# A change to a kernel

A Trainium2 kernel in Tile for eight cores. Each change is traced through the code before it is run; then its result is given, and at the end why.

## The inputs

From the reference program:

~~~python
D_MODEL = 1024
BATCH = 1
SEQ = 1024
DEPTH = 1
A_GROUPS = 4
A_GROUP_CH = 128
A_CHUNK = 128
A_WIDTH = A_GROUPS * A_GROUP_CH
B_HEADS = 4
B_HEAD_DIM = 128
B_CONV = 4
B_CHUNK = 64
B_WIDTH = B_HEADS * B_HEAD_DIM
C_PATTERNS = ((128, 1), (512, 4), (2048, 16))
C_GROUPS = 3
C_HEADS = 4
C_HEAD_DIM = 128
C_BLOCK = 128
C_WIDTH = C_HEADS * C_HEAD_DIM
C_QK_W = C_GROUPS * C_WIDTH
REL_BUCKETS = 32
REL_MAX_DIST = 2048
N_BRANCH = 3
BRANCH_W = 512
N_IN = 2 * A_WIDTH + 4 * B_WIDTH + 2 * B_HEADS + 2 * C_QK_W + C_WIDTH + N_BRANCH * D_MODEL
MOE_GROUPS = 4
MOE_EXPERTS_PER_GROUP = 8
MOE_EXPERTS = MOE_GROUPS * MOE_EXPERTS_PER_GROUP
MOE_TOPK = 2
MOE_FF = 512
MOE_BLOCK = 128
EPS = 1e-6
kernel_name = 'hybrid_gated_parallel_mixers_hier_moe'
~~~

The reference program's inputs, by name, type and shape, before any split over the cores:

~~~text
x: bfloat16 [1, 1024, 1024]
norm_mix_g: bfloat16 [1, 1024]
w_in: bfloat16 [1, 1024, 9736]
a_ln_g: bfloat16 [1, 512]
a_ln_b: bfloat16 [1, 512]
a_w_s: bfloat16 [1, 4, 128, 128]
a_b_s: bfloat16 [1, 4, 128]
b_conv_w: bfloat16 [1, 4, 1536]
b_a_log: bfloat16 [1, 4]
b_dt_bias: bfloat16 [1, 4]
b_norm_g: bfloat16 [1, 128]
rel_bias: bfloat16 [32, 12]
w_branch: bfloat16 [1, 3, 512, 1024]
w_out: bfloat16 [1, 1024, 1024]
norm_ffn_g: bfloat16 [1, 1024]
w_group: bfloat16 [1, 1024, 4]
w_expert: bfloat16 [1, 1024, 32]
w1: bfloat16 [1, 32, 1024, 512]
w3: bfloat16 [1, 32, 1024, 512]
w2: bfloat16 [1, 32, 512, 1024]
final_norm_g: bfloat16 [1024]
~~~

## The kernel

This version passes the check below. Parts that the changes do not touch are left out, as marked.

~~~python
import math
import ml_dtypes
import numpy as np
import concourse.bass as bass
from concourse import mybir
F = mybir.dt.float32
BF = mybir.dt.bfloat16
H = mybir.dt.float16
FR = mybir.dt.float32r
A = mybir.ActivationFunctionType
OP = mybir.AluOpType
AX = mybir.AxisListType
RG = [list(range(8))]
NEG = -30000.0
BIG = 1.0e30
def input_shard_spec():
    r8 = ("core_a", "core_b", "hbm")
    return {
        "w1": (None, r8, None, None),
        "w3": (None, r8, None, None),
        "w2": (None, r8, None, None),
    }
def _bucket(dist):
    n = np.maximum(dist, 0)
    large = 16 + (np.log(np.maximum(n, 1) / 16) / math.log(2048 / 16) * 16).astype(np.int32)
    large = np.minimum(large, 31)
    return np.where(n < 16, n, large).astype(np.int32)
# ... lines 28 to 49 left out
def _consts():
    i = np.arange(128)
    same = (i[:, None] // 64) == (i[None, :] // 64)
    ident = np.eye(128)
# ... lines 54 to 59 left out
    rows = [
# ... lines 61 to 63 left out
        np.tile(i[None, :] + 1, (128, 1)),
# ... lines 65 to 73 left out
NCON = 11
RB0 = 60 * 1024
RC0 = RB0 + 76 * 1024
NBYTES = {F: 4, BF: 2, H: 2, FR: 4, mybir.dt.int32: 4}
class Region:
    def __init__(self, pool, base):
        self.pool, self.top, self.tags = pool, base, {}
    def reserve(self, key, size, bufs=1):
        self.tags[key] = [self.top, size, bufs, 0]
        self.top += size * bufs
    def tile(self, shape, dt, name=None, tag=None, bufs=1, size=None):
        n = NBYTES[dt]
        for d in shape[1:]:
            n *= d
        key = tag or name
        if key not in self.tags:
            slot = (max(n, size or 0) + 63) // 64 * 64
            self.tags[key] = [self.top, slot, bufs, 0]
            self.top += slot * bufs
        ent = self.tags[key]
        base, slot, bufs, cnt = ent
        assert n <= slot, (name, n, slot)
        ent[3] += 1
        return self.pool.tile(shape, dt, name=name, tag="%s_%d" % (key, cnt), offset=base + cnt % bufs * slot)
NC0 = 4
(C_ID, C_TRI, C_ONE, C_IOTA) = range(4)
(C_U, C_SAME, C_MT, C_MP, C_ST, C_BD, C_LEQ) = range(7)
def kernel(tc, ins, outs):
    nc = tc.nc
    V, S, G, T, Y = nc.vector, nc.scalar, nc.gpsimd, nc.tensor, nc.sync
# ... lines 104 to 130 left out
    scr = nc.dram_tensor("bias_scr", [4, 128, 640], BF)
    def mm(o, l, r, start=True, stop=True, chk=False):
        return T.matmul(o, l, r, start=start, stop=stop, skip_group_check=chk)
    def rsqrt_col(dst, src, eps):
        G.tensor_scalar(dst, src, eps, None, OP.add)
        n = dst.shape[0]
        G.tensor_tensor(dst, dst, neghalf[:n, 0:1].to_broadcast(list(dst.shape)), OP.pow)
    from contextlib import ExitStack
    with ExitStack() as es:
        p0 = es.enter_context(tc.sbuf_pool(name="p0", bufs=1))
        ps = [es.enter_context(tc.psum_pool(name="ps", bufs=1))]
        def pj(shape=(128, 512), dt=F, name="pj"):
            return ps[0].tile(list(shape), dt, tag="pj", bufs=3, name=name)
        def sm(shape=(128, 512), dt=F, name="sm"):
            return ps[0].tile(list(shape), dt, tag="sm", bufs=3, name=name)
        def ga(shape=(128, 512), dt=F, name="ga"):
            return ps[0].tile(list(shape), dt, tag="ga", bufs=2, name=name)
        pm_ = es.enter_context(tc.sbuf_pool(name="pm", bufs=1))
        pA = Region(pm_, 0)
        hc = pA.tile([128, 8, 1024], H, tag="hc", name="hc")
        p1 = Region(pm_, RB0)
        pc = Region(pm_, RC0)
# ... lines 153 to 157 left out
        xB = [p1.tile([128, 1024], BF, name="xB%d" % n, tag="s%d" % n) for n in range(4)]
        for n in range(4):
            Y.dma_start(out=xB[n][:], in_=x[bass.ds(pp * 512 + n * 128, 128), :])
        identb = p0.tile([128, 128], BF, name="identb")
        S.dma_start(out=identb[:], in_=idb_d[:])
        xh = p1.tile([16, 1024], BF, tag="sa2", name="xh")
        S.dma_start(out=xh[:], in_=x[bass.ds(spid % 2 * 496, 16), :])
        con = p0.tile([128, NC0, 128], F, name="con")
        Y.dma_start(out=con[:, 0, :], in_=con_d[:][:, 0, :])
        gm = p0.tile([128, 8], BF, name="gm")
        Y.dma_start(out=gm[:], in_=ins["norm_mix_g"][0].rearrange("(k p) -> p k", p=128))
        per = p0.tile([128, 4], F, name="per")
        Y.dma_start(out=per[:], in_=per_d[:][bass.ds(pid, 1)].rearrange("o a b -> (o a) b"))
        cnm = p1.tile([128, NCON - NC0, 128], F, name="cnm")
        wB = p1.tile([128, 4, 8, 128], BF, tag="wB", name="wB")
        wBv = w_in[:, 1024:3072].rearrange("(k p) (j h c) -> p j k h c", p=128, j=4, h=4)
        wba8 = p1.tile([128, 8, 8], BF, name="wba8")
        def load_wB(j):
            Y.dma_start(
                out=wB[:, j], in_=wBv[:, j, :, bass.ds(hh, 1), :].rearrange("p k o c -> p k (o c)")
            )
# ... lines 179 to 181 left out
        cwb = p1.tile([128, 3, 4], BF, name="cwb")
        cwv = ins["b_conv_w"][0].rearrange("q (j h c) -> c j h q", j=3, h=4)
        def load_cw(j):
            Y.dma_start(out=cwb[:, j, :], in_=cwv[:, j, bass.ds(hh, 1), :].rearrange("c o q -> c (o q)"))
# ... lines 186 to 188 left out
        load_cw(2)
        Y.dma_start(out=cnm[:], in_=con_d[:][:, NC0:NCON, :])
        sc8 = p0.tile([128, 2, 4], BF, name="sc8")
        Y.dma_start(out=sc8[:, 0, :], in_=ins["b_a_log"][0:1, :].to_broadcast([128, 4]))
        Y.dma_start(out=sc8[:, 1, :], in_=ins["b_dt_bias"][0:1, :].to_broadcast([128, 4]))
        load_wB(3)
        Y.dma_start(out=con[:, 1:NC0, :], in_=con_d[:][:, 1:NC0, :])
        ngb = p0.tile([128, 1], BF, name="ngb")
        Y.dma_start(out=ngb[:], in_=ins["b_norm_g"][0].rearrange("(p o) -> p o", o=1))
        wCa = pA.tile([128, 4, 8, 128], BF, tag="wst", bufs=4, name="wCa")
        wCb = pA.tile([128, 4, 8, 128], BF, tag="wst", bufs=4, name="wCb")
        wvu = [pA.tile([128, 8, 512], BF, tag="wst", bufs=4, name="wvu%d" % q) for q in range(2)]
        wC = [wCa[:, j] for j in range(4)] + [wCb[:, j] for j in range(3)]
        wCq = w_in[:, 3080:6152].rearrange("(k p) (g h c) -> p g k h c", p=128, g=6, h=4)
        wCv = w_in[:, 6152:6664].rearrange("(k p) (h c) -> p k h c", p=128, h=4)
        for q, c0 in enumerate((512, 0)):
            lastw = Y.dma_start(out=wvu[q][:], in_=w_in[:, c0:c0 + 512].rearrange("(k p) c -> p k c", p=128))
        def load_wC():
          nonlocal lastw
          grd0 = p0.tile([1, 16], H, name="grd0")
          with tc.issue_after(lastw.ins):
            lastw = Y.dma_start(out=grd0[:], in_=ohn[0:1, 0, 0:16])
          with tc.issue_after(lastw.ins):
           for j in range(6):
            Y.dma_start(out=wC[j], in_=wCq[:, j, :, bass.ds(hh, 1), :].rearrange("p k o c -> p k (o c)"))
           Y.dma_start(out=wC[6], in_=wCv[:, :, bass.ds(hh, 1), :].rearrange("p k o c -> p k (o c)"))
        yd = [nc.dram_tensor("yd%d" % q, [1152, 512], BF) for q in range(2)]
        hd = nc.dram_tensor("h2_all", [1024, 1024], BF)
        rbb = pc.tile([32, 12], BF, name="rbb")
        Y.dma_start(out=rbb[:], in_=ins["rel_bias"][:, :])
        btab = pc.tile([33, 4, 640], BF, tag="lg", bufs=2, name="btab", size=5632)
        Y.dma_start(out=btab[:].rearrange("p a c -> p (a c)"), in_=bt_d[:][bass.ds(pp, 1)].rearrange("o a b -> (o a) b"))
        neghalf = p0.tile([128, 1], F, name="neghalf")
        V.memset(neghalf[:], -0.5)
        epst = p0.tile([128, 1], F, name="epst")
        V.memset(epst[:], 4e-6)
        ident = con[:, C_ID, :]
        gmf = p0.tile([128, 8], F, name="gmf")
        V.tensor_copy(gmf[:], gm[:])
        onesf = p0.tile([128, 128], F, name="onesf")
        G.memset(onesf[:], 1.0)
        onesr = p0.tile([128, 128], FR, name="onesr")
# ... lines 231 to 233 left out
        hi = p1.tile([128, 8, 528], BF, tag="hi", name="hi")
        lo = p1.tile([128, 8, 528], BF, tag="lo", name="lo")
        ss5 = p0.tile([128, 5], F, name="ss5")
        V.memset(ss5[:], 1.0)
        jnk = [p1.tile([128, 1024], BF, name="jnk%d" % q, tag="sq", bufs=2) for q in range(2)]
        pxt = [t(shape=(128, 2, 512), dt=BF, name="pxt") for t in (pj, pj, pj, sm)]
        def stat(n):
            if n % 2:
                V.tensor_tensor_reduce(
                    out=jnk[1][:], in0=xB[n][:], in1=xB[n][:], scale=1.0 / 1024, scalar=0.0,
                    op0=OP.mult, op1=OP.add, accum_out=ss5[:, n:n + 1],
                )
            else:
                S.activation(jnk[0][:], xB[n][:], A.Square, scale=1.0 / 32, accum_out=ss5[:, n:n + 1])
# ... lines 248 to 265 left out
        rs5 = p0.tile([128, 5], F, name="rs5")
        G.tensor_tensor(rs5[:], ss5[:], neghalf[:, 0:1].to_broadcast([128, 5]), OP.pow)
        ssh = p0.tile([16, 1], F, name="ssh")
# ... lines 269 to 272 left out
        rsb = p1.tile([128, 528], F, name="rsb")
# ... lines 274 to 277 left out
        ohi = pc.tile([128, 8, 128], BF, name="ohi")
        olo = pc.tile([128, 8, 128], BF, name="olo")
        ohn = pc.tile([128, 8, 128], H, name="ohn")
# ... lines 281 to 286 left out
        phs = p1.tile([128, 8, 16], F, tag="xh", name="phs")
# ... lines 288 to 290 left out
        rso = p0.tile([128, 2], F, name="rso")
# ... lines 292 to 301 left out
        cw = p1.tile([128, 3, 4], F, name="cw")
        with tc.issue_after(anc.ins):
            V.tensor_copy(cw[:, 0:2], cwb[:, 0:2])
        wba = p1.tile([128, 8, 2], BF, name="wba")
# ... lines 306 to 310 left out
        ab = p0.tile([128, 2], F, name="ab")
# ... lines 312 to 314 left out
        silu2 = p1.tile([128, 3, 512], F, name="silu2")
        zs = p1.tile([128, 512], F, name="zs")
        def b_proj(js, ps_):
            prs_ = [ps_(name="pr") for j in js]
            for k in range(8):
                for j, pr in zip(js, prs_):
                    mm(pr[:], wB[:, j, k, :], hi[:, k, 16:528], k == 0, False)
                    mm(pr[:], wB[:, j, k, :], lo[:, k, 16:528], False, k == 7)
            return prs_
        def b_conv(j, pr):
# ... lines 325 to 328 left out
            raw = p1.tile([128, 528], F, tag="raw", bufs=2, name="raw")
# ... lines 330 to 335 left out
            acc = p1.tile([128, 512], F, tag="acc", bufs=2, name="acc")
# ... lines 337 to 341 left out
            th = p1.tile([128, 512], F, tag="th", bufs=2, name="th")
# ... lines 343 to 353 left out
        pbs = p1.tile([128, 4, 2], F, name="pbs")
        V.tensor_tensor(pbs[:], pba[:], rs5[:, 0:4].unsqueeze(2).to_broadcast([128, 4, 2]), OP.mult)
        sp = p1.tile([128, 4], F, name="sp")
        S.activation(sp[:], pbs[:, :, 1], A.Softplus, bias=ab[:, 1:2])
        ea = p1.tile([128, 1], F, name="ea")
        S.activation(ea[:], ab[:, 0:1], A.Exp)
        gg = p1.tile([128, 4], F, name="gg")
        V.tensor_scalar(gg[:], sp[:], ea[:], -1.0, OP.mult, OP.mult)
        be = p1.tile([128, 4], F, name="be")
# ... lines 363 to 367 left out
        for j in (1, 0):
            sq = p1.tile([128, 512], FR, tag="sq", bufs=2, name="sq")
# ... lines 370 to 372 left out
            rts[j] = p1.tile([128, 512], F, tag="rt", bufs=2, name="rt")
# ... lines 374 to 380 left out
        def blk(ap, n):
            return ap[:, n * 128:(n + 1) * 128]
# ... lines 383 to 385 left out
        gc = p1.tile([128, 4], F, name="gc")
        V.tensor_copy(gc[:], pgc[:, 0, :])
        ed = p1.tile([128, 4], F, name="ed")
        V.tensor_tensor(ed[:], pgc[:, 1, :], gc[:], OP.subtract)
        S.activation(ed[:], ed[:], A.Exp)
        egc = p1.tile([128, 4], F, name="egc")
# ... lines 392 to 395 left out
        DT = p1.tile([128, 512], F, tag="raw", bufs=2, name="DT")
        DN = p1.tile([128, 512], F, tag="raw", bufs=2, name="DN")
# ... lines 398 to 402 left out
        qd = p1.tile([128, 512], F, tag="sa2", name="qd")
# ... lines 404 to 408 left out
        egl = p1.tile([128, 8], F, name="egl")
# ... lines 410 to 413 left out
        bm = p1.tile([128, 512], F, tag="th", bufs=2, name="bm")
# ... lines 415 to 423 left out
        L = p1.tile([128, 512], F, tag="s0", name="L")
        for n in range(4):
            lastL = V.scalar_tensor_tensor(blk(L, n), blk(pkk, n), be[:, n:n + 1], blk(DN, n), OP.mult, OP.mult)
        LT = p1.tile([128, 512], F, tag="s1", name="LT")
# ... lines 428 to 432 left out
        at = p1.tile([128, 512], F, tag="th", bufs=2, name="at")
        V.scalar_tensor_tensor(at[:], pkq[:], 128.0 ** -0.5, DT[:], OP.mult, OP.mult)
        def v4(ap):
            return ap.rearrange("p (n c) -> p n c", n=4)
        bdb = cnm[:, C_BD:C_BD + 1, :].to_broadcast([128, 4, 128])
        id4 = con[:, C_ID:C_ID + 1, :].to_broadcast([128, 4, 128])
        X = p1.tile([128, 512], H, tag="s2", name="X")
        XT = p1.tile([128, 512], H, tag="s3", name="XT")
        V.tensor_tensor(v4(X[:]), v4(L[:]), bdb, OP.mult)
        V.tensor_tensor(v4(XT[:]), v4(LT[:]), bdb, OP.mult)
        NN = p1.tile([128, 512], H, name="NN")
        G.tensor_tensor(NN[:], L[:], X[:], OP.subtract)
        R = p1.tile([128, 512], H, tag="acc", bufs=2, name="R")
        V.tensor_tensor(v4(R[:]), id4, v4(XT[:]), OP.subtract)
        def sqmm(l, r, name):
            p = sm(name=name)
            for n in range(4):
                mm(blk(p, n), blk(l, n), blk(r, n))
            return p
        def h16(tag, name):
            return p1.tile([128, 512], H, tag=tag, bufs=2, name=name)
        Xp, XTp = X, XT
        for rnd in range(3):
# ... lines 456 to 463 left out
            Rn = p1.tile([128, 512], H, tag="acc", bufs=2, name="Rn")
            V.tensor_tensor(Rn[:], R[:], prr[:], OP.add)
            R = Rn
# ... lines 467 to 470 left out
        QT = h16("XTn", "QT")
        S.activation(QT[:], pq1[:], A.Copy)
        pq0 = sqmm(R, NN, "pq0")
        Q = h16("Xn", "Q")
# ... lines 475 to 478 left out
        ZT = h16("Xn", "ZT")
# ... lines 480 to 487 left out
        th = p1.tile([128, 512], F, tag="sq", bufs=2, name="thz")
# ... lines 489 to 492 left out
        ng = p1.tile([128, 1], F, name="ng")
# ... lines 494 to 501 left out
        big1 = p1.tile([128, 2, 4, 256], F, tag="hi", name="big1")
        big2 = p1.tile([128, 2, 4, 256], F, tag="lo", name="big2")
        big3 = p1.tile([128, 2, 8, 128], F, tag="wB", name="big3")
# ... lines 505 to 507 left out
        bh = p1.tile([128, 4], F, name="bh")
        V.tensor_scalar(bh[:], be[:], 0.5, None, OP.mult)
        bg = p1.tile([128, 4], F, name="bg")
        V.tensor_tensor(bg[:], be[:], egc[:], OP.mult)
        for n in range(4):
            S.activation(rhs[:, n, 0:128], blk(pvt, n), A.Copy, scale=bh[:, n:n + 1])
            S.activation(rhs[:, n, 128:256], blk(pkt, n), A.Copy, scale=bg[:, n:n + 1])
            for c in range(2):
                V.tensor_scalar(kd[:, 2 * n + c, :], blk(pkt, n), ed[:, n:n + 1], per[:, 2 + c:3 + c], OP.mult, OP.mult)
        def pairs(lhs, rhs_, out_):
            for half in range(2):
                py = sm((128, 2, 256), name="py")
                for q in range(2):
                    n = half * 2 + q
                    mm(py[:, q, :], blk(lhs, n), rhs_[:, n, :])
                out_(slice(half * 2, half * 2 + 2), py)
        rh16 = p1.tile([128, 4, 256], H, tag="rt", bufs=2, name="rh16")
        yy16 = p1.tile([128, 4, 256], H, tag="rt", bufs=2, name="yy16")
        V.tensor_copy(rh16[:, 0:2], rhs[:, 0:2])
        G.tensor_copy(rh16[:, 2:4], rhs[:, 2:4])
        def to16(hs, py):
            (S.activation(yy16[:, hs, :], py[:], A.Copy) if hs.start else V.tensor_copy(yy16[:, hs, :], py[:]))
        def first(hs, py):
            V.tensor_copy(ya_[:, hs, :], py[:])
            G.tensor_tensor(y0[:, hs, :], rhs[:, hs, :], ya_[:, hs, :], OP.subtract)
        def resid(hs, py):
            V.tensor_tensor(rh16[:, hs, :], y0[:, hs, :], py[:], OP.subtract)
        def correct(hs, py):
            V.tensor_tensor(ya_[:, hs, :], ya_[:, hs, :], py[:], OP.add)
# ... lines 537 to 553 left out
        st = p1.tile([128, 9, 128], F, tag="silu2", name="st")
        gp = p1.tile([128, 8, 128], F, tag="hi", name="gp")
        gq = p1.tile([128, 512], F, tag="raw", bufs=2, name="gq")
# ... lines 557 to 573 left out
        for c in range(1, 8):
            mm(pgq[:, c * 64:(c + 1) * 64], gp[:, c, :], qd[:, c * 64:(c + 1) * 64])
        S.activation(gq[:, 64:512], pgq[:, 64:512], A.Copy)
        po = sm(name="po")
        for n in range(4):
            mm(blk(po, n), ya_[:, n, 0:128], blk(at, n), n == 0, False)
        for c in range(1, 8):
            mm(po[:, c * 64:(c + 1) * 64], st[:, c, :], qd[:, c * 64:(c + 1) * 64], False, False)
        stsc = V.tensor_scalar(
            st[:, 0, :], sall[:, bass.ds(vh * 2, 1), :].rearrange("p o f -> p (o f)"), s1c, None, OP.mult
        )
        pomm = mm(po[:], st[:, 0, :], gq[:], False, True)
        osb = p1.tile([128, 512], F, tag="acc", bufs=2, name="osb")
        S.activation(osb[:], po[:], A.Copy)
        sq = p1.tile([128, 512], FR, tag="sq", bufs=2, name="sqo")
        V.tensor_tensor(sq[:], osb[:], osb[:], OP.mult)
# ... lines 590 to 592 left out
        rt = p1.tile([128, 512], F, tag="raw", bufs=2, name="rto")
        eps6 = p0.tile([128, 1], F, name="eps6")
        V.memset(eps6[:], 1e-6)
        S.activation(rt[:], pn[:], A.Ln, scale=1.0 / 128, bias=eps6[:])
        S.activation(rt[:], rt[:], A.Exp, scale=-0.5)
        V.tensor_tensor(osb[:], osb[:], rt[:], OP.mult)
        ysnd = p1.tile([128, 4, 2, 256], H, tag="wB", name="ysnd")
        for s_ in range(2):
            S.activation(ysnd[:, :, s_, 0:128], v4(osb[:]), A.Copy)
            V.tensor_tensor(ysnd[:, :, s_, 128:256], v4(osb[:]), ysnd[:, :, s_, 0:128], OP.subtract)
        yrb = p0.tile([128, 8, 256], H, name="yrb")
        with tc.collective(replica_groups=RG, shared_outs=[yrb[:]], sems=1) as cc:
            (rv,) = cc.sems
            inc = cc.remote_dma_broadcast_einops(
                yrb[:], ysnd[:].rearrange("p h s f -> p (h s) f"), remote_sem=rv, rearrange="R p S f -> S p R f"
            )
            cc.wait_inc(rv, inc, acquire=[yrb[:]])
        lng = pc.tile([128, 2, 512], BF, name="lng")
        Y.dma_start(out=lng[:, 0, :], in_=ins["a_ln_g"][0:1, :].to_broadcast([128, 512]))
        Y.dma_start(out=lng[:, 1, :], in_=ins["a_ln_b"][0:1, :].to_broadcast([128, 512]))
        wsb = pc.tile([128, 4, 128], BF, name="wsb")
        Y.dma_start(out=wsb[:], in_=ins["a_w_s"][0].rearrange("g t s -> t g s"))
        bsb = pc.tile([128, 4], BF, name="bsb")
        Y.dma_start(out=bsb[:], in_=ins["a_b_s"][0].rearrange("g t -> t g"))
        hcv = hc[:].rearrange("p (h s) (k i q) -> p s h k i q", s=2, k=8, q=2)
        tq = tpid % 2
        def toks(k, other, s0=0, s1=2, h0=0, h1=4):
            q_ = (1 - tq) if other else tq
            return hcv[:, s0:s1, h0:h1, k, :, bass.ds(q_, 1)].rearrange("p s h i o -> p s h (i o)")
        rbf = pc.tile([33, 3], BF, name="rbf")
        V.memset(rbf[:], 1.0)
        with tc.issue_after(lastL.ins):
          V.tensor_copy(
            rbf[:32, :], rbb[:].rearrange("b (g h) -> b g h", g=3)[:, :, bass.ds(vh, 1)].rearrange("b g o -> b (g o)")
        )
        brow = pc.tile([128, 4, 640], BF, tag="lg", bufs=2, name="brow")
        for a, g in ((0, 0), (1, 0), (2, 1), (3, 2)):
            for c0, c1 in ((0, 512), (512, 640)):
                pb_ = ga((128, c1 - c0), name="pb_")
                mm(pb_[:], rbf[:, g:g + 1].to_broadcast([33, 128]), btab[:, a, c0:c1])
                S.activation(brow[:, a, c0:c1], pb_[:], A.Copy)
        S.dma_start(out=scr[:, :, :].rearrange("a p c -> p a c"), in_=brow[:])
        bias = pc.tile([128, 1408], BF, name="bias")
# ... lines 636 to 638 left out
        qTc = pc.tile([128, 3, 512], BF, name="qTc")
        kTc = pc.tile([128, 2048], BF, name="kTc")
        kofs = (0, 1024, 1536)
        for g in range(3):
            pq = pj(name="pq")
            for k in range(8):
                mm(pq[:], wC[g][:, k, :], toks(k, 0), k == 0, k == 7)
            S.activation(qTc[:, g, :], pq[:], A.Copy, scale=128.0 ** -0.5)
            for half in range(2 if g == 0 else 1):
                pk2 = pj(name="pk2")
                for k in range(8):
                    mm(pk2[:], wC[3 + g][:, k, :], toks(k, half), k == 0, k == 7)
                S.activation(kTc[:, kofs[g] + half * 512:kofs[g] + (half + 1) * 512], pk2[:], A.Copy)
        vt = pc.tile([128, 8, 128], BF, name="vt")
        vT = pc.tile([128, 2, 512], BF, name="vT")
        for o_ in range(2):
            pv = pj(name="pv")
            for k in range(8):
                mm(pv[:], wC[6][:, k, :], toks(k, o_), k == 0, k == 7)
            S.activation(vT[:, o_, :], pv[:], A.Copy)
        pvt8 = pj((128, 8, 128), BF, name="pvt8")
        for n in range(8):
            T.transpose(pvt8[:, n, :], vT[:, n // 4, n % 4 * 128:n % 4 * 128 + 128], identb[:])
        S.activation(vt[:], pvt8[:], A.Copy)
        ycs = p0.tile([128, 8, 64], BF, name="ycs")
        def att_logits(b):
# ... lines 665 to 678 left out
            lg = pc.tile([128, 1408], F, tag="lg", bufs=2, name="lg")
            mx = pc.tile([128, 4], F, tag="mx", bufs=2, name="mx")
# ... lines 681 to 692 left out
        def att_soft(b, m0, m1, w0, w1_, w2_, lg, mx, secs):
            nm = pc.tile([128, 1], F, tag="nm", bufs=2, name="nm")
            V.tensor_reduce(nm[:], mx[:], AX.X, OP.max)
            V.tensor_scalar(nm[:], nm[:], -1.0, None, OP.mult)
            P = pc.tile([128, 1408], BF, tag="P", bufs=2, name="P")
            dn = pc.tile([128, 4], F, tag="dn", bufs=2, name="dn")
            for si, (o0, wd, pin) in enumerate(secs):
                S.activation(P[:, o0:o0 + wd], lg[:, o0:o0 + wd], A.Exp, bias=nm[:], accum_out=dn[:, si:si + 1])
            rd = pc.tile([128, 1], F, tag="rd", bufs=2, name="rd")
            V.tensor_reduce(rd[:], dn[:], AX.X, OP.add)
            V.reciprocal(rd[:], rd[:])
            Pn = pc.tile([128, 6, 128], BF, tag="Pn", bufs=2, name="Pn")
# ... lines 705 to 708 left out
            V.tensor_scalar(Pf[:, 512:512 + w0], P[:, 512 - w0:512], rd[:], None, OP.mult)
            return m0, Pn
        def att_out(b, m0, Pn):
            slots = [(m, m) for m in range(b + 1)] + [(4 + m - m0, 4 + m) for m in range(m0, b + 1)]
            ptp = pj((128, 6, 128), BF, name="ptp")
            PT = pc.tile([128, 6, 128], BF, tag="PT", bufs=2, name="PT")
            for sl, _ in slots:
                T.transpose(ptp[:, sl, :], Pn[:, sl, :], identb[:])
            V.tensor_copy(PT[:, 0:b + 1, :], ptp[:, 0:b + 1, :])
            S.activation(PT[:, 4:4 + b + 1 - m0, :], ptp[:, 4:4 + b + 1 - m0, :], A.Copy)
            pyc = pj((128, 128), name="pyc")
            for i_, (sl, vtile) in enumerate(slots):
                mm(pyc[:], vt[:, vtile, :], PT[:, sl, :], i_ == 0, i_ == len(slots) - 1)
            ydst = ycs[:].rearrange("p (h s) f -> p s h f", s=2)[:, b // 2, b * 2 % 4:b * 2 % 4 + 2, :]
            S.activation(ydst, pyc[:].rearrange("p (d c) -> p d c", d=2), A.Copy)
        st_ = att_soft(0, *att_logits(0))
        for b in range(4):
            with ExitStack() as eb:
                if b >= 1:
                    eb.enter_context(tc.issue_after(stsc.ins))
                nx = att_logits(b + 1) if b < 3 else None
                att_out(b, *st_)
                if nx:
                    st_ = att_soft(b + 1, *nx)
        ycr = p0.tile([128, 8, 64], BF, name="ycr")
        with tc.collective(replica_groups=RG, shared_outs=[ycr[:]], sems=1, stream="c") as cc:
            (rv,) = cc.sems
            inc = cc.remote_dma_broadcast_einops(ycr[:], ycs[:], remote_sem=rv, rearrange="R p S f -> S p R f")
            cc.wait_inc(rv, inc, acquire=[ycr[:]])
        def lo_pass(p, lhs, src, k0, last):
            for q in range(4):
                mm(p, lhs[:, k0 + q, :], src[:, q, :], False, last and q == 3)
        def own_proj(c0, name, w=None):
            p = ga(name=name)
            for k in range(8):
                mm(p[:], ohi[:, k, :], w[:, k, :], k == 0, False)
            for q in range(2):
                lo_pass(p[:], olo, w[:, 4 * q:4 * q + 4, :], 4 * q, q == 1)
            return p
        bsf = pc.tile([128, 4], F, name="bsf")
        with tc.issue_after(lastL.ins):
            V.tensor_copy(bsf[:], bsb[:])
        pws = ga((128, 4, 128), BF, name="pws")
        for g in range(4):
            T.transpose(pws[:, g, :], wsb[:, g, :], identb[:])
        wsT = pc.tile([128, 4, 128], F, name="wsT")
        V.tensor_tensor(wsT[:], pws[:], cnm[:, C_LEQ:C_LEQ + 1, :].to_broadcast([128, 4, 128]), OP.mult)
        pvv = own_proj(512, "pvv", wvu[0])
        vv = pc.tile([128, 512], F, name="vv")
        S.activation(vv[:], pvv[:], A.Gelu_apprx_tanh, scale=rso[:, 0:1])
        puu = own_proj(0, "puu", wvu[1])
        uu = pc.tile([128, 512], F, name="uu")
        S.activation(uu[:], puu[:], A.Gelu_apprx_tanh, scale=rso[:, 0:1])
        bst = pc.tile([128, 6], F, name="bst")
        V.bn_stats(bst[:], vv[:])
        mv = pc.tile([128, 2], F, name="mv")
        V.bn_aggr(mv[:], bst[:])
        rsv = pc.tile([128, 1], F, name="rsv")
        rsqrt_col(rsv[:], mv[:, 1:2], 1e-6)
        V.tensor_scalar(vv[:], vv[:], mv[:, 0:1], rsv[:], OP.subtract, OP.mult)
        V.tensor_tensor(vv[:], vv[:], lng[:, 0, :], OP.mult)
        V.tensor_tensor(vv[:], vv[:], lng[:, 1, :], OP.add)
        psv = ga((128, 4, 128), name="psv")
        for g in range(4):
            mm(psv[:, g, :], wsT[:, g, :], vv[:, g * 128:(g + 1) * 128])
        for g in range(4):
            gs = slice(g * 128, (g + 1) * 128)
            V.scalar_tensor_tensor(uu[:, gs], psv[:, g, :], bsf[:, g:g + 1], uu[:, gs], OP.add, OP.mult)
        pya = ga((128, 4, 128), name="pya")
        for g in range(4):
            T.transpose(pya[:, g, :], uu[:, g * 128:(g + 1) * 128], ident)
        yah = p0.tile([128, 4, 128], H, name="yah")
        yal = p0.tile([128, 4, 128], H, name="yal")
        S.activation(yah[:], pya[:], A.Copy)
        V.tensor_tensor(yal[:], pya[:], yah[:], OP.subtract)
        gt = pA.tile([128, 3, 1024], F, tag="gt", name="gt")
        zt = p0.tile([128, 256], BF, name="zt")
        G.memset(zt[:], 0.0)
        for q in range(2):
            Y.dma_start(
                out=yd[q][:, :].rearrange("(p k) f -> p (k f)", p=128).rearrange("p (k f) -> p k f", f=256),
                in_=zt[:].unsqueeze(1).to_broadcast([128, 18, 256]),
            )
        pw = Region(pm_, RB0)
        hcx = Region(pm_, 0)
        w1s, w3s, w2s = [None] * 4, [None] * 4, [None] * 4
        for t_, nm_, e_ in (
            (w1s, "w1", 0), (w3s, "w3", 0), (w1s, "w1", 1), (w3s, "w3", 1), (w2s, "w2", 0), (w2s, "w2", 1),
            (w1s, "w1", 2), (w3s, "w3", 2), (w2s, "w2", 2), (w1s, "w1", 3), (w3s, "w3", 3), (w2s, "w2", 3),
        ):
            t_[e_] = (hcx if e_ == 0 and nm_ != "w2" else pw).tile(
                [128, 4, 1024] if nm_ == "w2" else [128, 8, 512], BF, name="%ss%d" % (nm_, e_)
            )
        def ew(t, src):
            return Y.dma_start(out=t[:], in_=src.rearrange("(k p) c -> p k c", p=128))
        lastd = None
        def after(fn):
            nonlocal lastd
            if lastd is None:
                lastd = fn()
                return
            with tc.issue_after(lastd.ins):
                lastd = fn()
        def ld_e(t, nm, e):
            return lambda: ew(t[e], ins[nm][0, e])
        wgt = [None] * 6
        def ld_g(j):
            def f():
                wgt[j] = pA.tile([128, 8, 512], BF, tag="wst", bufs=4, name="wg%d" % j)
                return ew(wgt[j], w_in[:, 6664 + j * 512:7176 + j * 512])
            return f
        def ld_wbr(b):
            def f():
                wbrt[b] = pA.tile([128, 4, 1024], BF, tag="wst", bufs=4, name="wbr%d" % b)
                return ew(wbrt[b], ins["w_branch"][0, b])
            return f
        wbrt = [None, None, None]
        after(ld_g(0))
        after(ld_g(1))
        after(ld_e(w1s, "w1", 0))
        after(ld_e(w3s, "w3", 0))
        after(ld_g(2))
        after(ld_g(3))
        after(ld_e(w1s, "w1", 1))
        after(ld_g(4))
        after(ld_e(w3s, "w3", 1))
        after(ld_g(5))
        after(ld_wbr(0))
        after(ld_e(w2s, "w2", 0))
        after(ld_wbr(2))
        after(ld_wbr(1))
        for j in range(6):
            ge = ExitStack()
            if j >= 3:
                ge.enter_context(tc.issue_after(pomm.ins))
            pg = own_proj(6664 + j * 512, "pg", wgt[j])
            ge.close()
            S.activation(gt[:, j // 2, (j % 2) * 512:(j % 2 + 1) * 512], pg[:], A.Tanh, scale=rso[:, 1:2])
        wbrA = wbrt[0]
        for hf in range(2):
            cs = slice(hf * 512, (hf + 1) * 512)
            bra = ga(name="bra")
            for k in range(4):
                mm(bra[:], yah[:, k, :], wbrA[:, k, cs], k == 0, False)
            lo_pass(bra[:], yal, wbrA[:, :, cs], 0, True)
            V.scalar_tensor_tensor(gt[:, 0, cs], gt[:, 0, cs], 1.0, bra[:], OP.add, OP.mult)
        pl = Region(pm_, pw.top)
        gfb = pl.tile([128, 1024], BF, name="gfb")
        gob = pl.tile([128, 1024], BF, name="gob")
        wr = pl.tile([128, 8, 36], BF, name="wr")
        xo = pl.tile([128, 1024], BF, name="xo")
        rc = pl.tile([128, 8, 4, 3], H, name="rc")
        c2 = p0.tile([128, 2], F, name="c2")
        Y.dma_start(out=c2[:], in_=c2_d[:])
        gfc = p0.tile([128, 8], BF, name="gfc")
        Y.dma_start(out=gfc[:], in_=ins["norm_ffn_g"][0].rearrange("(k p) -> p k", p=128))
        wos = [None, None]
        def ld_wos(b):
            def f():
                wos[b] = pA.tile([128, 4, 1024], BF, tag="wst", bufs=4, name="wos%d" % b)
                return ew(wos[b], ins["w_out"][0, b * 512:(b + 1) * 512])
            return f
        after(ld_wos(0))
        after(ld_wos(1))
        wbr = wbrt
        after(lambda: Y.dma_start(out=xo[:], in_=x[bass.ds((pp * 4 + hh) * 128, 128), :]))
        after(lambda: Y.dma_start(out=wr[:, :, 0:4], in_=ins["w_group"][0].rearrange("(k p) c -> p k c", p=128)))
        after(lambda: Y.dma_start(out=wr[:, :, 4:36], in_=ins["w_expert"][0].rearrange("(k p) c -> p k c", p=128)))
        after(lambda: Y.dma_start(out=gfb[:], in_=ins["norm_ffn_g"][0:1, :].to_broadcast([128, 1024])))
        after(lambda: Y.dma_start(out=rc[:], in_=rc_d[:]))
        after(lambda: Y.dma_start(out=gob[:], in_=ins["final_norm_g"].rearrange("(o d) -> o d", o=1).to_broadcast([128, 1024])))
        for nm, t, e in (("w2", w2s, 1), ("w1", w1s, 2), ("w3", w3s, 2), ("w2", w2s, 2)):
            after(ld_e(t, nm, e))
        yc = pl.tile([128, 4, 128], BF, tag="hd", bufs=4, name="yc")
        for q in range(2):
# ... lines 884 to 887 left out
        for hf in range(2):
            cs = slice(hf * 512, (hf + 1) * 512)
            brc = ga(name="brc")
            for k in range(4):
                mm(brc[:], yc[:, k, :], wbr[2][:, k, cs], k == 0, k == 3)
            V.scalar_tensor_tensor(gt[:, 2, cs], gt[:, 2, cs], 1.0, brc[:], OP.add, OP.mult)
            V.tensor_tensor(gt[:, 0, cs], gt[:, 0, cs], gt[:, 2, cs], OP.add)
        yb = pl.tile([128, 4, 256], H, tag="xT", bufs=2, name="yb")
# ... lines 896 to 899 left out
        mh = pl.tile([128, 8, 128], H, tag="xT", bufs=2, name="mh")
        ml = pl.tile([128, 8, 128], H, name="ml")
        for hf in range(2):
            cs = slice(hf * 512, (hf + 1) * 512)
            brb = ga(name="brb")
            for k in range(4):
                mm(brb[:], yb[:, k, 0:128], wbr[1][:, k, cs], k == 0, False)
            lo_pass(brb[:], yb[:, :, 128:256], wbr[1][:, :, cs], 0, True)
            V.scalar_tensor_tensor(gt[:, 1, cs], gt[:, 1, cs], 1.0, brb[:], OP.add, OP.mult)
            V.tensor_tensor(gt[:, 0, cs], gt[:, 0, cs], gt[:, 1, cs], OP.add)
            pm = sm((128, 4, 128), name="pm")
            for q in range(4):
                T.transpose(pm[:, q, :], gt[:, 0, (hf * 4 + q) * 128:(hf * 4 + q + 1) * 128], ident)
            ks = slice(hf * 4, hf * 4 + 4)
            S.activation(mh[:, ks, :], pm[:], A.Copy)
            V.tensor_tensor(ml[:, ks, :], pm[:], mh[:, ks, :], OP.subtract)
        x2 = pl.tile([128, 1024], F, name="x2")
        h2T = pl.tile([128, 8, 128], F, name="h2T")
        jk = pl.tile([128, 1024], BF, tag="th_", name="jk")
        xg = pl.tile([128, 1024], F, name="xg")
        ss2 = p0.tile([128, 2], F, name="ss2")
# ... lines 921 to 935 left out
        rs2 = p0.tile([128, 1], F, name="rs2")
        V.tensor_scalar(rs2[:], ss2[:, 0:1], ss2[:, 1:2], 1e-6, OP.add, OP.add)
        G.tensor_tensor(rs2[:], rs2[:], neghalf[:], OP.pow)
        h2b = pl.tile([128, 1024], BF, name="h2b")
        S.activation(h2b[:, 0:512], xg[:, 0:512], A.Copy, scale=rs2[:])
        V.tensor_scalar(h2b[:, 512:1024], xg[:, 512:1024], rs2[:], None, OP.mult)
        wrf = pl.tile([128, 8, 36], F, name="wrf")
# ... lines 943 to 946 left out
        gmx = p0.tile([128, 1], F, name="gmx")
        V.tensor_reduce(gmx[:], plg[:, 0:4], AX.X, OP.max)
        oh = p0.tile([128, 4], F, name="oh")
        V.tensor_scalar(oh[:], plg[:, 0:4], gmx[:], None, OP.is_equal)
        sel4 = p0.tile([128, 4, 8], F, name="sel4")
# ... lines 952 to 954 left out
        sel = p0.tile([128, 8], F, name="sel")
        V.tensor_reduce(sel[:], sel4[:].rearrange("p g e -> p e g"), AX.X, OP.add)
        t8 = p0.tile([128, 8], F, name="t8")
        V.max(t8[:], sel[:])
        ngx = p0.tile([128, 2], F, name="ngx")
        V.tensor_scalar(ngx[:, 0:1], gmx[:], rs2[:], -1.0, OP.mult, OP.mult)
        V.tensor_scalar(ngx[:, 1:2], t8[:, 0:1], rs2[:], -1.0, OP.mult, OP.mult)
        eg = p0.tile([128, 4], F, name="eg")
        den = p0.tile([128, 1], F, name="den")
        S.activation(eg[:], plg[:, 0:4], A.Exp, scale=rs2[:], bias=ngx[:, 0:1], accum_out=den[:])
        e8 = p0.tile([128, 8], F, name="e8")
        S.activation(e8[:], sel[:], A.Exp, scale=rs2[:], bias=ngx[:, 1:2])
        g8 = p0.tile([128, 8], F, name="g8")
        V.scalar_tensor_tensor(g8[:], sel[:], t8[:, 1:2], e8[:], OP.is_ge, OP.mult)
        dd2 = p0.tile([128, 1], F, name="dd2")
# ... lines 970 to 972 left out
        gw = p0.tile([128, 4, 8], F, name="gw")
# ... lines 974 to 977 left out
        gall = pl.tile([128, 8, 32], F, tag="hd", bufs=4, name="gall")
        hdv = hd[:, :].rearrange("(r p) f -> p r f", p=128)
        with tc.collective(replica_groups=RG, shared_outs=[hd[:, :], gall[:]], sems=3) as cc:
# ... lines 981 to 988 left out
            )
            cc.wait_inc(cc.sems[1], i1, acquire=[gall[:]])
            cc.wait_inc(cc.sems[0], i0, acquire=[hd[:, :]])
            cc.wait_inc(cc.sems[2], i2, acquire=[hd[:, :]])
        tri16 = p0.tile([128, 2, 128], BF, name="tri16")
        with tc.issue_after(lastL.ins):
            V.tensor_copy(tri16[:], con[:, C_TRI:C_TRI + 2, :])
        itx = pl.tile([128, 128, 8], H, name="itx")
        G.tensor_copy(itx[:], con[:, C_IOTA, :].unsqueeze(2).to_broadcast([128, 128, 8]))
        gmy = gall[:, :, bass.ds(vpid * 4, 4)]
        msk = p0.tile([128, 4, 8], BF, name="msk")
# ... lines 1000 to 1004 left out
        pos = p0.tile([128, 4, 8], H, name="pos")
# ... lines 1006 to 1010 left out
        mxc = p0.tile([128, 1], F, name="mxc")
        mxi = p0.tile([128, 1], mybir.dt.int32, name="mxi")
        Sm = pA.tile([128, 4, 128, 8], H, tag="wst", bufs=4, name="Sm")
        def gather(e, q=None):
            V.tensor_tensor(Sm[:, e], itx[:], pos[:, e:e + 1, :].to_broadcast([128, 128, 8]), OP.is_equal)
            psl = sm((128, 3), name="psl")
            for j in range(8):
                mm(psl[:], Sm[:, e, :, j], rc[:, j, e, :], j == 0, j == 7)
            gii = p0.tile([128, 2], mybir.dt.int32, tag="gii", bufs=4, name="gii")
            V.tensor_copy(gii[:, 0:1], psl[:, 0:1])
            dum = p0.tile([128, 1], F, tag="dum", bufs=4, name="dum")
            V.tensor_scalar(dum[:], psl[:, 0:1], c2[:, 0:1], None, OP.add)
            V.scalar_tensor_tensor(gii[:, 1:2], psl[:, 1:2], c2[:, 1:2], dum[:], OP.mult, OP.add)
            slg = p0.tile([128, 1], F, tag="slg", bufs=4, name="slg")
            V.tensor_copy(slg[:], psl[:, 2:3])
            xe = pl.tile([128, 1024], BF, tag="xe", bufs=4, name="xe")
            G.indirect_dma_start(xe[:], None, hd[:, :], bass.IndirectOffsetOnAxis(ap=gii[:, 0:1], axis=0))
            return xe, gii, slg
        def hidden(e, xe):
            pst = sm((128, 8, 128), BF, name="pst")
            for k in range(8):
                T.transpose(pst[:, k, :], xe[:, k * 128:(k + 1) * 128], identb[:])
            xt_ = pl.tile([128, 8, 128], BF, tag="xT", bufs=2, name="xT")
            V.tensor_copy(xt_[:, 0:4], pst[:, 0:4])
            S.activation(xt_[:, 4:8], pst[:, 4:8], A.Copy)
            ph1, ph3 = pj((128, 4, 128), name="ph1"), pj((128, 4, 128), name="ph3")
            for ph_, w in ((ph1, w1s[e]), (ph3, w3s[e])):
                for f in range(4):
                    fs = slice(f * 128, (f + 1) * 128)
                    for k in range(8):
                        mm(ph_[:, f, :], w[:, k, fs], xt_[:, k, :], k == 0, k == 7)
            th_ = pl.tile([128, 4, 128], F, tag="th_", name="th_")
            S.activation(th_[:], ph1[:], A.Tanh, scale=0.5)
            V.scalar_tensor_tensor(th_[:], th_[:], 1.0, ph1[:], OP.add, OP.mult)
            hd_ = pl.tile([128, 4, 128], BF, tag="hd", bufs=4, name="hd")
            V.scalar_tensor_tensor(hd_[:], th_[:], 0.5, ph3[:], OP.mult, OP.mult)
            return hd_
        def outp(e, hd_, gii, slg, q):
            py_ = ga(name="py_")
            for f in range(4):
                mm(py_[:], hd_[:, f, :], w2s[e][:, f, q * 512:(q + 1) * 512], f == 0, f == 3)
            ye = pl.tile([128, 512], BF, tag="ye", bufs=4, name="ye")
            S.activation(ye[:], py_[:], A.Copy, scale=slg[:])
            G.indirect_dma_start(
                yd[q][:, :], bass.IndirectOffsetOnAxis(ap=gii[:, 1:2], axis=0), ye[:], None, compute_op=OP.add
            )
        gs_ = [gather(e) for e in range(4)]
        grd = p0.tile([1, 16], BF, name="grd")
        after(lambda: Y.dma_start(out=grd[:], in_=gs_[3][0][0:1, 0:16]))
        for nm, t in (("w1", w1s), ("w3", w3s), ("w2", w2s)):
            after(ld_e(t, nm, 3))
        V.tensor_reduce(mxc[:], pct[:], AX.X, OP.max)
        V.tensor_copy(mxi[:], mxc[:])
        cnt = nc.values_load(mxi[0:1, 0:1], min_val=0, max_val=1024)
        hds = []
        for e in range(4):
            hds.append(hidden(e, gs_[e][0]))
            outp(e, hds[e], gs_[e][1], gs_[e][2], 0)
        for e in range(4):
            outp(e, hds[e], gs_[e][1], gs_[e][2], 1)
        def more(rd_):
            with tc.If(cnt > 128 * rd_):
                V.tensor_scalar(pos[:], pos[:], -128.0, None, OP.add)
                for e in range(4):
                    xe, gii, slg = gather(e)
                    h_ = hidden(e, xe)
                    for q in range(2):
                        outp(e, h_, gii, slg, q)
                if rd_ < 7:
                    more(rd_ + 1)
        more(1)
        yin = [pA.tile([128, 8, 512], BF, tag="wst", bufs=4, name="yin%d" % q) for q in range(2)]
        with tc.collective(replica_groups=RG, shared_outs=[yin[0][:], yin[1][:]], sems=2) as cc:
            incs = [
                cc.remote_dma_broadcast_einops(
                    yin[q][:], yd[q][0:1024, :].rearrange("(s p) f -> p s f", p=128), remote_sem=cc.sems[q],
                    rearrange="R p S f -> S p R f",
                )
                for q in range(2)
            ]
            for q in range(2):
                cc.wait_inc(cc.sems[q], incs[q], acquire=[yin[q][:]])
        ssf = p0.tile([128, 2], F, name="ssf")
        of = [pl.tile([128, 512], BF, tag="ye", bufs=4, name="of%d" % q) for q in range(2)]
        for hf in range(2):
            cs = slice(hf * 512, (hf + 1) * 512)
            pf = pj(name="pf")
            for r in range(8):
                mm(pf[:], identb[:], yin[hf][:, r, :], r == 0, r == 7)
            V.tensor_tensor(x2[:, cs], x2[:, cs], pf[:], OP.add)
            S.activation(of[hf][:], x2[:, cs], A.Square, scale=1.0 / 32, accum_out=ssf[:, hf:hf + 1])
        rsf = p0.tile([128, 1], F, name="rsf")
        V.tensor_scalar(rsf[:], ssf[:, 0:1], ssf[:, 1:2], 1e-6, OP.add, OP.add)
        G.tensor_tensor(rsf[:], rsf[:], neghalf[:], OP.pow)
        oall = [pA.tile([128, 8, 512], BF, name="oall%d" % q, tag="wst", bufs=4) for q in range(2)]
        for q in range(2):
            cs = slice(q * 512, (q + 1) * 512)
            V.scalar_tensor_tensor(of[q][:], x2[:, cs], rsf[:], gob[:, cs], OP.mult, OP.mult)
        with tc.collective(replica_groups=RG, shared_outs=[oall[0][:], oall[1][:]], sems=2) as cc:
            incs = [
                cc.remote_dma_broadcast_einops(oall[q][:], of[q][:], remote_sem=cc.sems[q], repeat="R p f -> S p R f")
                for q in range(2)
            ]
            for q in range(2):
                cc.wait_inc(cc.sems[q], incs[q], acquire=[oall[q][:]])
        for q in range(2):
            for s_ in range(2):
# ... lines 1118 to 1122 left out
~~~

## The check

Each version is built for the chip and then run in the instruction-level simulator with its race detector on. The run must end, and the outputs must be finite and agree with the reference within bounds. A version can fail by a data race, a semaphore race, a deadlock, NaN or inf, wrong values, a read of memory that it has not written, or a refusal by the build. The simulator fills memory that was never written with NaN and refuses most reads of bytes that still belong to an earlier tile. Tile gives a tile its slot at its first write; tiles of one tag take their slots in the order in which the code first writes them, while other ready work may be reordered; a deadlock over slots is found when the kernel is built.

## Change 1, to the kernel above

~~~diff
--- before.py
+++ after.py
@@ -195,9 +195,9 @@
         Y.dma_start(out=con[:, 1:NC0, :], in_=con_d[:][:, 1:NC0, :])
         ngb = p0.tile([128, 1], BF, name="ngb")
         Y.dma_start(out=ngb[:], in_=ins["b_norm_g"][0].rearrange("(p o) -> p o", o=1))
+        wvu = [pA.tile([128, 8, 512], BF, tag="wst", bufs=4, name="wvu%d" % q) for q in range(2)]
         wCa = pA.tile([128, 4, 8, 128], BF, tag="wst", bufs=4, name="wCa")
         wCb = pA.tile([128, 4, 8, 128], BF, tag="wst", bufs=4, name="wCb")
-        wvu = [pA.tile([128, 8, 512], BF, tag="wst", bufs=4, name="wvu%d" % q) for q in range(2)]
         wC = [wCa[:, j] for j in range(4)] + [wCb[:, j] for j in range(3)]
         wCq = w_in[:, 3080:6152].rearrange("(k p) (g h c) -> p g k h c", p=128, g=6, h=4)
         wCv = w_in[:, 6152:6664].rearrange("(k p) (h c) -> p k h c", p=128, h=4)
@@ -614,6 +614,52 @@
         Y.dma_start(out=wsb[:], in_=ins["a_w_s"][0].rearrange("g t s -> t g s"))
         bsb = pc.tile([128, 4], BF, name="bsb")
         Y.dma_start(out=bsb[:], in_=ins["a_b_s"][0].rearrange("g t -> t g"))
+        def lo_pass(p, lhs, src, k0, last):
+            for q in range(4):
+                mm(p, lhs[:, k0 + q, :], src[:, q, :], False, last and q == 3)
+        def own_proj(c0, name, w=None):
+            p = ga(name=name)
+            for k in range(8):
+                mm(p[:], ohi[:, k, :], w[:, k, :], k == 0, False)
+            for q in range(2):
+                lo_pass(p[:], olo, w[:, 4 * q:4 * q + 4, :], 4 * q, q == 1)
+            return p
+        bsf = pc.tile([128, 4], F, name="bsf")
+        with tc.issue_after(lastL.ins):
+            V.tensor_copy(bsf[:], bsb[:])
+        pvv = own_proj(512, "pvv", wvu[0])
+        vv = pc.tile([128, 512], F, name="vv")
+        S.activation(vv[:], pvv[:], A.Gelu_apprx_tanh, scale=rso[:, 0:1])
+        puu = own_proj(0, "puu", wvu[1])
+        uu = pc.tile([128, 512], F, name="uu")
+        S.activation(uu[:], puu[:], A.Gelu_apprx_tanh, scale=rso[:, 0:1])
+        bst = pc.tile([128, 6], F, name="bst")
+        V.bn_stats(bst[:], vv[:])
+        mv = pc.tile([128, 2], F, name="mv")
+        V.bn_aggr(mv[:], bst[:])
+        rsv = pc.tile([128, 1], F, name="rsv")
+        rsqrt_col(rsv[:], mv[:, 1:2], 1e-6)
+        V.tensor_scalar(vv[:], vv[:], mv[:, 0:1], rsv[:], OP.subtract, OP.mult)
+        V.tensor_tensor(vv[:], vv[:], lng[:, 0, :], OP.mult)
+        V.tensor_tensor(vv[:], vv[:], lng[:, 1, :], OP.add)
+        pws = ga((128, 4, 128), BF, name="pws")
+        for g in range(4):
+            T.transpose(pws[:, g, :], wsb[:, g, :], identb[:])
+        wsT = pc.tile([128, 4, 128], F, name="wsT")
+        V.tensor_tensor(wsT[:], pws[:], cnm[:, C_LEQ:C_LEQ + 1, :].to_broadcast([128, 4, 128]), OP.mult)
+        psv = ga((128, 4, 128), name="psv")
+        for g in range(4):
+            mm(psv[:, g, :], wsT[:, g, :], vv[:, g * 128:(g + 1) * 128])
+        for g in range(4):
+            gs = slice(g * 128, (g + 1) * 128)
+            V.scalar_tensor_tensor(uu[:, gs], psv[:, g, :], bsf[:, g:g + 1], uu[:, gs], OP.add, OP.mult)
+        pya = ga((128, 4, 128), name="pya")
+        for g in range(4):
+            T.transpose(pya[:, g, :], uu[:, g * 128:(g + 1) * 128], ident)
+        yah = p0.tile([128, 4, 128], H, name="yah")
+        yal = p0.tile([128, 4, 128], H, name="yal")
+        S.activation(yah[:], pya[:], A.Copy)
+        V.tensor_tensor(yal[:], pya[:], yah[:], OP.subtract)
         hcv = hc[:].rearrange("p (h s) (k i q) -> p s h k i q", s=2, k=8, q=2)
         tq = tpid % 2
         def toks(k, other, s0=0, s1=2, h0=0, h1=4):
@@ -735,52 +781,6 @@
             (rv,) = cc.sems
             inc = cc.remote_dma_broadcast_einops(ycr[:], ycs[:], remote_sem=rv, rearrange="R p S f -> S p R f")
             cc.wait_inc(rv, inc, acquire=[ycr[:]])
-        def lo_pass(p, lhs, src, k0, last):
-            for q in range(4):
-                mm(p, lhs[:, k0 + q, :], src[:, q, :], False, last and q == 3)
-        def own_proj(c0, name, w=None):
-            p = ga(name=name)
-            for k in range(8):
-                mm(p[:], ohi[:, k, :], w[:, k, :], k == 0, False)
-            for q in range(2):
-                lo_pass(p[:], olo, w[:, 4 * q:4 * q + 4, :], 4 * q, q == 1)
-            return p
-        bsf = pc.tile([128, 4], F, name="bsf")
-        with tc.issue_after(lastL.ins):
-            V.tensor_copy(bsf[:], bsb[:])
-        pws = ga((128, 4, 128), BF, name="pws")
-        for g in range(4):
-            T.transpose(pws[:, g, :], wsb[:, g, :], identb[:])
-        wsT = pc.tile([128, 4, 128], F, name="wsT")
-        V.tensor_tensor(wsT[:], pws[:], cnm[:, C_LEQ:C_LEQ + 1, :].to_broadcast([128, 4, 128]), OP.mult)
-        pvv = own_proj(512, "pvv", wvu[0])
-        vv = pc.tile([128, 512], F, name="vv")
-        S.activation(vv[:], pvv[:], A.Gelu_apprx_tanh, scale=rso[:, 0:1])
-        puu = own_proj(0, "puu", wvu[1])
-        uu = pc.tile([128, 512], F, name="uu")
-        S.activation(uu[:], puu[:], A.Gelu_apprx_tanh, scale=rso[:, 0:1])
-        bst = pc.tile([128, 6], F, name="bst")
-        V.bn_stats(bst[:], vv[:])
-        mv = pc.tile([128, 2], F, name="mv")
-        V.bn_aggr(mv[:], bst[:])
-        rsv = pc.tile([128, 1], F, name="rsv")
-        rsqrt_col(rsv[:], mv[:, 1:2], 1e-6)
-        V.tensor_scalar(vv[:], vv[:], mv[:, 0:1], rsv[:], OP.subtract, OP.mult)
-        V.tensor_tensor(vv[:], vv[:], lng[:, 0, :], OP.mult)
-        V.tensor_tensor(vv[:], vv[:], lng[:, 1, :], OP.add)
-        psv = ga((128, 4, 128), name="psv")
-        for g in range(4):
-            mm(psv[:, g, :], wsT[:, g, :], vv[:, g * 128:(g + 1) * 128])
-        for g in range(4):
-            gs = slice(g * 128, (g + 1) * 128)
-            V.scalar_tensor_tensor(uu[:, gs], psv[:, g, :], bsf[:, g:g + 1], uu[:, gs], OP.add, OP.mult)
-        pya = ga((128, 4, 128), name="pya")
-        for g in range(4):
-            T.transpose(pya[:, g, :], uu[:, g * 128:(g + 1) * 128], ident)
-        yah = p0.tile([128, 4, 128], H, name="yah")
-        yal = p0.tile([128, 4, 128], H, name="yal")
-        S.activation(yah[:], pya[:], A.Copy)
-        V.tensor_tensor(yal[:], pya[:], yah[:], OP.subtract)
         gt = pA.tile([128, 3, 1024], F, tag="gt", name="gt")
         zt = p0.tile([128, 256], BF, name="zt")
         G.memset(zt[:], 0.0)
@@ -825,10 +825,10 @@
         wbrt = [None, None, None]
         after(ld_g(0))
         after(ld_g(1))
+        after(ld_g(2))
+        after(ld_g(3))
         after(ld_e(w1s, "w1", 0))
         after(ld_e(w3s, "w3", 0))
-        after(ld_g(2))
-        after(ld_g(3))
         after(ld_e(w1s, "w1", 1))
         after(ld_g(4))
         after(ld_e(w3s, "w3", 1))
@@ -877,7 +877,7 @@
         after(lambda: Y.dma_start(out=gfb[:], in_=ins["norm_ffn_g"][0:1, :].to_broadcast([128, 1024])))
         after(lambda: Y.dma_start(out=rc[:], in_=rc_d[:]))
         after(lambda: Y.dma_start(out=gob[:], in_=ins["final_norm_g"].rearrange("(o d) -> o d", o=1).to_broadcast([128, 1024])))
-        for nm, t, e in (("w2", w2s, 1), ("w1", w1s, 2), ("w3", w3s, 2), ("w2", w2s, 2)):
+        for nm, t, e in (("w2", w2s, 1), ("w1", w1s, 2)):
             after(ld_e(t, nm, e))
         yc = pl.tile([128, 4, 128], BF, tag="hd", bufs=4, name="yc")
         for q in range(2):
@@ -1057,17 +1057,16 @@
         gs_ = [gather(e) for e in range(4)]
         grd = p0.tile([1, 16], BF, name="grd")
         after(lambda: Y.dma_start(out=grd[:], in_=gs_[3][0][0:1, 0:16]))
-        for nm, t in (("w1", w1s), ("w3", w3s), ("w2", w2s)):
-            after(ld_e(t, nm, 3))
+        for nm, t, e in (("w3", w3s, 2), ("w2", w2s, 2), ("w1", w1s, 3), ("w3", w3s, 3), ("w2", w2s, 3)):
+            after(ld_e(t, nm, e))
         V.tensor_reduce(mxc[:], pct[:], AX.X, OP.max)
         V.tensor_copy(mxi[:], mxc[:])
         cnt = nc.values_load(mxi[0:1, 0:1], min_val=0, max_val=1024)
         hds = []
         for e in range(4):
             hds.append(hidden(e, gs_[e][0]))
-            outp(e, hds[e], gs_[e][1], gs_[e][2], 0)
-        for e in range(4):
-            outp(e, hds[e], gs_[e][1], gs_[e][2], 1)
+            for q in range(2):
+                outp(e, hds[e], gs_[e][1], gs_[e][2], q)
         def more(rd_):
             with tc.If(cnt > 128 * rd_):
                 V.tensor_scalar(pos[:], pos[:], -128.0, None, OP.add)
~~~

### Trace

1. Hunks in order.
 - Hunk 1 creates `wvu` before `wCa`/`wCb`, all under tag `wst` (4 slots of 8192 bytes).
 - Hunks 2 and 3 move the A branch (`lo_pass`, `own_proj`, `bsf` to `yal`) ahead of the C branch, with `pws`/`wsT` now after the `vv` normalisation. They touch `ga` order, `pc` offsets and `p0` names.
 - Hunk 4 puts `ld_g(2)`, `ld_g(3)` before the `w1`/`w3` loads of expert 0.
 - Hunk 5 drops `w3`,2 and `w2`,2 from the early loads; hunk 6 issues them after `grd` and merges the two `outp` loops, touching `ga`, `ye`, `yd`.

2. Slots of `wst`: `offset=base + cnt % bufs * slot`. Counts 0..3 are now wvu0, wvu1, wCa, wCb. Count 4 (wg0) takes slot 0 after wvu0; wg1 slot 1 after wvu1; wg2 and wg3 slots 2 and 3 after wCa and wCb. Both kinds are 8192 bytes (8\*512\*2 and 4\*8\*128\*2). Does any later tile change its slot? wg4, wg5 take 0, 1; wbr0, wbr2, wbr1 take 2, 3, 0; wos0, wos1 take 1, 2; Sm takes 3; yin takes 0, 1; oall takes 2, 3. The order of `ld_g` and `ld_wbr` calls among themselves is unchanged, so these numbers stand.

3. Does the A branch now read a name that does not exist yet? `ohi`, `olo`, `rso`, `cnm`, `lastL`, `wvu`, `ident`, `identb`, `neghalf` are all made earlier. `lng`, `wsb`, `bsb` get their DMAs just above the new place. `wsT` is written by `V.tensor_tensor(wsT[:], pws[:], ...)` before the `psv` matmuls, and `pws` by the transposes above it. `own_proj` for the gates still follows its definition. Every first read has its writer.

4. PSUM tag `ga`, 2 banks. New order: pvv, puu, pws, psv, pya, then eight `pb_`, then six `pg`. pws can take pvv's bank once the Gelu has read it; psv can take puu's; pya can take pws's after `wsT`. psv needs `vv`, fed by pvv alone, and its reader needs `bsf`, held behind `lastL`. Could `pb_` wait on A while A waits on C? A reads no C tile. `lastL` and all of B stand earlier in the code, so no backward edge forms.

5. `pc` offsets. `rbb` takes 64 bytes, `lg` 2\*5632, then `ohi`, `olo`, `ohn` 2048 each; `lng` starts at 17472 as before. From the tile after `bsb` on, the A tiles (bsf 64, vv 2048, uu 2048, three of 64, wsT 2048 = 6400) come first and the C tiles shift up. The sum is the same. `pl` starts at RC0 + 4096. Its tiles loaded early by DMA (gfb, gob, wr, xo, rc) end at RC0 + 11008, inside the unmoved `lg` slots. Later ones (`ml`, `x2`, `h2T` among them) meet shifted tiles. Can one be needed before the tile under it ends? `ml` comes from `gt`, which already consumed `yah` and `yc`, the end products of A and attention. No cycle follows.

6. The load chain: g0, g1, g2, g3, w1_0, w3_0, w1_1, g4. g0 and g1 need pvv and puu finished. g2 and g3 need the C projections' reads of `wC`. w1_0 and w3_0 fill the 16384 bytes of `hc`, released by the same projections. Does a C projection need a load queued behind g2? Its weights come from `load_wC`, whose call is in left-out lines, but its chain hangs on `lastw` of `wvu`, not on `lastd`. g4 needs only `pg` 0, fed by g0; w1_1 sits over B tiles s0..s3, and B uses no load of this chain. The chain advances.

7. `after(ld_e(...))` for w3_2 and w2_2 now follows `grd`, which reads `gs_[3][0]`. The gathers need `hd`, `pos`, `rc` and Sm, none of them expert weights. `hidden(2)` and `outp(2, ...)` are coded after the loads, so their RAW edges exist. All twelve weight loads are issued once.

8. Merged loop: e=0 runs `outp` q 0, 1; e=3 ends with q 1. `ye` rotates over 4, `ga` has 2. Accumulating DMAs on one `yd[q]` need ordering, since the Trainium skill's DMA page says an accumulate can lose a write that lands in between. Each is a traced write of `yd[q]`, and Tile makes the semaphore waits for that WAW, in e order as before. `hd_` tiles take slots 2, 3, 0, 1: e=2 reuses `yc`'s place and e=3 `gall`'s, whose readers come earlier.

9. No fault is found. The riskiest new access is wg0 overwriting wvu0 in slot 0 while C has yet to run; it closes on `pvv = own_proj(512, "pvv", wvu[0])`, the only reader, which stands before `after(ld_g(0))` and is waited on. The left-out call of `load_wC` remains slightly open. The forecast is that the check passes.

Verdict before the run: it passes the check (chance of passing: 88 in 100).

### Result

The version passed the check.

## Why change 1 passed

A near version deadlocked:

~~~text
concourse.bass_interp.DeadlockException: Deadlock detected!
Tile gii_2194 (needed by I-2182, BassTileConditionalBlock from kernel.py::1070) is waiting for a slot of tag 'gii' (without tag= or offset=, a tile's tag is its name) of pool 'p0' (bufs=4); all of that tag's slots are held by gii_1713, gii_1734, gii_1755, gii_1776.
If the tiles on a line above must be live at the same time, raise bufs= for their tag or give some of them another tag.
Core 0, ins I-5672, InstRemoteDMABroadcastHostgenTriggerAnt from kernel.py::1088 deadlocked waiting for instruction I-4163, InstDMACopy from kernel.py::1054 to complete in instruction I-5672
[cut]
~~~

From that version to this one:

~~~diff
--- before.py
+++ after.py
@@ -1066,5 +1066,6 @@
         for e in range(4):
             hds.append(hidden(e, gs_[e][0]))
-            outp(e, hds[e], gs_[e][1], gs_[e][2], 0)
+            for q in range(2):
+                outp(e, hds[e], gs_[e][1], gs_[e][2], q)
         def more(rd_):
             with tc.If(cnt > 128 * rd_):
@@ -1080,15 +1081,11 @@
         yin = [pA.tile([128, 8, 512], BF, tag="wst", bufs=4, name="yin%d" % q) for q in range(2)]
         with tc.collective(replica_groups=RG, shared_outs=[yin[0][:], yin[1][:]], sems=2) as cc:
-            incs = []
-            for q in range(2):
-                if q:
-                    for e in range(4):
-                        outp(e, hds[e], gs_[e][1], gs_[e][2], 1)
-                incs.append(
-                    cc.remote_dma_broadcast_einops(
-                        yin[q][:], yd[q][0:1024, :].rearrange("(s p) f -> p s f", p=128), remote_sem=cc.sems[q],
-                        rearrange="R p S f -> S p R f",
-                    )
+            incs = [
+                cc.remote_dma_broadcast_einops(
+                    yin[q][:], yd[q][0:1024, :].rearrange("(s p) f -> p s f", p=128), remote_sem=cc.sems[q],
+                    rearrange="R p S f -> S p R f",
                 )
+                for q in range(2)
+            ]
             for q in range(2):
                 cc.wait_inc(cc.sems[q], incs[q], acquire=[yin[q][:]])
~~~

The place most open to breaking is the rewritten `outp` loop in front of `more(1)`. `gather` makes `gii` with `bufs=4`, and the four first-round gathers fill all four slots. Each `gii` is last read by the q=1 `outp`, as the scatter offset `gii[:, 1:2]`. Inside `tc.If(cnt > 128 * rd_)`, `gather` needs a new `gii`.

Here `for q in range(2): outp(e, hds[e], gs_[e][1], gs_[e][2], q)` puts all eight `outp` calls before `more(1)`, so every old `gii` can be released without the block.

The near version left the four q=1 calls in the collective after `more(1)`. Its message says that `gii_2194`, needed by a `BassTileConditionalBlock`, waits while `gii_1713`, `gii_1734`, `gii_1755` and `gii_1776` hold the slots. Those are the four first-round tiles: in the printed code only `gather` makes the tag, and it is called four times ahead of the block. The message does not name their readers; the printed code gives the q=1 `outp` as the last. The late calls accumulate into `yd[1]`, which the block also accumulates into, so code order puts them behind the block: a cycle. The send I-5672 waiting for DMA I-4163 is likely its downstream effect.

The rule comes from the message and the code: a block's new tile needs a slot whose old readers, where they stand outside the block, do not depend on the block. The kernel before the change met it with its separate q=1 loop, also ahead of `more(1)`.

On a chip. No chip run of this version is shown, and a pass in the simulator leaves that open.

The trace in hindsight. The deciding place was the one step 8 walked: both q values of `outp` for e=0 to 3. Recounted: `wst` counts 4 to 19, the 6400 bytes of A tiles, `pl` at RC0 + 4096 with early tiles ending at RC0 + 11008, twelve weight loads, and `hd` slots 2, 3, 0, 1 all hold. Step 8 checked `ye`, `ga`, `yd` and `hd` but never tested the four `gii` slots against the gathers inside `more(1)`, so the real slot risk was left unclosed. Step 9 ranked wg0 over wvu0 as riskiest instead. The open doubt in steps 6 and 9, the left-out call of `load_wC`, is settled by the run, in the simulator only. Step 4's `ga` order also leaves any use in left-out lines uncounted.

To carry over. When calls that read pooled tiles move around a `tc.If` block that makes tiles of the same tag, count the tag's slots and, for each slot of an older tile that the block needs, check that the tile's last read does not depend on the block.
